# A change to a kernel

A Trainium2 kernel in Tile for eight cores. Each change is traced through the code before it is run; then its result is given, and at the end why.

## The inputs

From the reference program:

~~~python
D_MODEL = 1024
BATCH = 1
SEQ = 256
DEPTH = 2
N_MIXERS = 2
N_HEADS = 16
HEAD_DIM = D_MODEL // N_HEADS
MOBA_BLOCK = 256
MOBA_TOPK = 3
Q_CHUNK = 128
POOL_WINDOWS = (2, 4, 8, 16)
N_POOL_GROUPS = len(POOL_WINDOWS)
POOL_GROUP_DIM = D_MODEL // N_POOL_GROUPS
D_FF = ((8 * D_MODEL // 3 + 127) // 128) * 128
N_ATTN_LAYERS = (DEPTH + N_MIXERS - 1) // N_MIXERS
N_POOL_LAYERS = DEPTH // N_MIXERS
EPS = 1e-6
NEG = -1e30
kernel_name = "hybrid_moba_pool_macaron"
_drawn_inputs = setup_float32
def setup_float32(seed: int = 0) -> dict:
    key = jax.random.key(0)
    ks = jax.random.split(key, 11)
    f32 = jnp.float32
    x = jax.random.normal(ks[0], (BATCH, SEQ, D_MODEL), f32)
    ln_gains = 1.0 + 0.02 * jax.random.normal(ks[1], (DEPTH, 3, D_MODEL), f32)
    ffn_w_gate = jax.random.normal(ks[2], (DEPTH, 2, D_MODEL, D_FF), f32) * D_MODEL ** -0.5
    ffn_w_up = jax.random.normal(ks[3], (DEPTH, 2, D_MODEL, D_FF), f32) * D_MODEL ** -0.5
    ffn_w_down = jax.random.normal(ks[4], (DEPTH, 2, D_FF, D_MODEL), f32) * D_FF ** -0.5
    attn_w_qkv = jax.random.normal(ks[5], (N_ATTN_LAYERS, D_MODEL, 3 * D_MODEL), f32) * D_MODEL ** -0.5
    attn_w_o = jax.random.normal(ks[6], (N_ATTN_LAYERS, D_MODEL, D_MODEL), f32) * D_MODEL ** -0.5
    pool_w = jax.random.normal(ks[7], (N_POOL_LAYERS, N_POOL_GROUPS, POOL_GROUP_DIM, POOL_GROUP_DIM), f32) * POOL_GROUP_DIM ** -0.5
    pool_scale = 1.0 + 0.1 * jax.random.normal(ks[8], (N_POOL_LAYERS, D_MODEL), f32)
    final_gain = 1.0 + 0.02 * jax.random.normal(ks[9], (D_MODEL,), f32)
    return {"x": x, "ln_gains": ln_gains, "ffn_w_gate": ffn_w_gate, "ffn_w_up": ffn_w_up,
            "ffn_w_down": ffn_w_down, "attn_w_qkv": attn_w_qkv, "attn_w_o": attn_w_o,
            "pool_w": pool_w, "pool_scale": pool_scale, "final_gain": final_gain}
def setup_float32(seed=0):
    import zlib
    import numpy as np
    out = dict(_drawn_inputs(seed))
    spreads = {}
    factors = {}
    for name, (base, spread) in spreads.items():
        noise = np.random.default_rng([zlib.crc32(name.encode()), seed]).standard_normal(out[name].shape)
        drawn = base * np.exp(spread * noise) if base else spread * noise
        out[name] = __import__('jax').numpy.asarray(drawn.astype(out[name].dtype))
    for name, factor in factors.items():
        out[name] = (out[name] * factor).astype(out[name].dtype)
    return out
def setup_inputs():
    return {k: jnp.asarray(v).astype(jnp.bfloat16) for k, v in setup_float32(0).items()}
~~~

## The kernel

This version passes the check below.

~~~python
import numpy as np
from concourse import mybir
import concourse.bass as bass
AX = ("core_a", "core_b", "hbm")
D, S, DFF, F = 1024, 256, 2816, 352
EPS = 1e-6
BF = mybir.dt.bfloat16
FP = mybir.dt.float32
ACT = mybir.ActivationFunctionType
ALU = mybir.AluOpType
ENG = mybir.EngineType
def input_shard_spec():
    return {
        "ffn_w_gate": (None, None, None, AX),
        "ffn_w_up": (None, None, None, AX),
        "ffn_w_down": (None, None, AX, None),
        "attn_w_o": (None, None, AX),
        "pool_w": (None, ("core_a", "core_b"), None, "hbm"),
        "pool_scale": (None, AX),
        "final_gain": (AX,),
    }
def _alibi_table():
    q = np.arange(128)[:, None]
    k = np.arange(256)[None, :]
    dist = 128 + q - k
    t = np.zeros((8, 128, 2, 256), np.float32)
    for c in range(8):
        for i in range(2):
            slope = np.float32(2.0 ** (-8.0 * (2 * c + i + 1) / 16))
            t[c, :, i, :] = np.where(dist >= 0, -8 * slope * dist.astype(np.float32), np.float32(-8e30))
    return t
def _pool_table(np_bf):
    t = np.arange(128)[:, None]
    tp = np.arange(128)[None, :]
    out = np.zeros((8, 128, 3, 128), np.float32)
    for c in range(8):
        w = (2, 4, 8, 16)[c // 2]
        d = tp - t
        inwin = (d >= 0) & (d < w)
        out[c, :, 0, :] = np.where(inwin, 1.0 / np.minimum(tp + 1, w), 0.0) - (d == 0)
        out[c, :, 1, :] = np.where(inwin, 1.0 / w, 0.0) - (d == 0)
        d2 = d + 128
        out[c, :, 2, :] = np.where((d2 >= 0) & (d2 < w), 1.0 / w, 0.0)
    return out.astype(np_bf)
def kernel(tc, ins, outs):
    nc = tc.nc
    np_bf = mybir.dt.np(BF) if hasattr(mybir.dt, "np") else None
    if np_bf is None:
        import ml_dtypes
        np_bf = ml_dtypes.bfloat16
    ident_np = np.eye(128, dtype=np.float32)
    t_alibi = nc.inline_tensor(_alibi_table(), name="alibi_tab")
    t_pool = nc.inline_tensor(_pool_table(np_bf), name="pool_tab")
    t_idb = nc.inline_tensor(np.concatenate([ident_np, 0.5 * ident_np], 1).astype(np_bf), name="ident_tab")
    t_idf = nc.inline_tensor(ident_np, name="identf_tab")
    out = outs[0]
    with tc.sbuf_pool(name="sb", bufs=1) as sb, tc.psum_pool(name="ps", bufs=1) as ps:
        cnt = [0]
        ROT = dict(snd=3, s=1, pr=2, dgs=2, ptb=2, o=2, sq=2, xg=4, res=4, resg=4, dg=2, rb=4, gs=2, sl=2, s2=2, a=2,
                   ms=4, vb=2, rc=4, ot=2, sf=2, junk=2, ssrow=4)
        def T(shape, dt, nm):
            cnt[0] += 1
            if nm in ROT:
                return sb.tile(shape, dt, name=f"{nm}_{cnt[0]}", tag=nm, bufs=ROT[nm])
            return sb.tile(shape, dt, name=f"{nm}_{cnt[0]}")
        def P(shape, tag, dt=FP, bufs=1):
            cnt[0] += 1
            return ps.tile(shape, dt, name=f"p{tag}_{cnt[0]}", tag=tag, bufs=bufs)
        idb = T([128, 256], BF, "idb")
        idf = T([128, 128], FP, "idf")
        ident, halfid = idb[:, 0:128], idb[:, 128:256]
        onesf = T([128, 128], FP, "onesf")
        onesb = T([128, 1], BF, "onesb")
        mhalf = T([128, 1], FP, "mhalf")
        ones8 = T([8, 128], BF, "ones8")
        ones1 = T([1, 128], BF, "ones1")
        xt = [T([128, 1024], BF, "xt") for _ in range(2)]
        x0 = [T([128, 8, 128], BF, "x0") for _ in range(2)]
        g0row = T([8, 128], BF, "g0row")
        g0 = T([128, 8], FP, "g0")
        sqj = T([128, 1024], BF, "sqj")
        grow = T([6, 128], BF, "grow")
        prow = T([1, 128], BF, "prow")
        wz = T([128, 512], BF, "wz")
        warm = T([128, 1], FP, "warm")
        gfrow = T([1, 128], BF, "gfrow")
        gcol = T([128, 8], FP, "gcol")
        psg = T([128, 1], FP, "psg")
        pscol = T([128, 1], FP, "pscol")
        gfb = T([128, 128], FP, "gfb")
        alibi = T([128, 2, 256], FP, "alibi")
        pmat = T([128, 3, 128], BF, "pmat")
        wg = [T([128, 8, 384], BF, f"wg{f}") for f in range(4)]
        wu = [T([128, 8, 384], BF, f"wu{f}") for f in range(4)]
        wd = [T([128, 3, 1024], BF, f"wd{f}") for f in range(4)]
        wqkv = T([128, 8, 3, 128], BF, "wqkv")
        wo = T([128, 8, 128], BF, "wo")
        wpool = T([128, 2, 128], BF, "wpool")
        RX = [x0] + [[T([128, 8, 128], BF, f"rx{n}") for _ in range(2)] for n in range(1, 6)]
        RS = [None] + [[T([8, 128], BF, f"rs{n}") for _ in range(2)] for n in range(1, 6)]
        RA = [[T([128, 8, 128], BF, f"ra{n}") for _ in range(2)] for n in range(4)]
        RO = [T([128, 8, 128], BF, "ro") for _ in range(2)]
        RF = [T([128, 8, 65], FP, "rf") for _ in range(2)]
        recvs = [t[:] for g in RX[1:] + RS[1:] + RA for t in g] + [t[:] for t in RO + RF]
        nc.vector.memset(wz[:], 0.0)
        nc.vector.memset(mhalf[:], -0.5)
        dma = nc.sync.dma_start
        dma(out=xt[0][:], in_=ins["x"][0, 0:128, :])
        nc.scalar.dma_start(out=idb[:], in_=t_idb[:, :])
        nc.scalar.dma_start(out=g0row[:], in_=ins["ln_gains"][0, 0].rearrange("(k p) -> k p", k=8))
        nc.scalar.activation(out=warm[:], in_=mhalf[:], func=ACT.Silu)
        def ffn_loads(f):
            l, i = f // 2, f % 2
            g = ins["ffn_w_gate"][l, i].rearrange("(k p) f -> p k f", p=128)
            u = ins["ffn_w_up"][l, i].rearrange("(k p) f -> p k f", p=128)
            r = []
            for w, src in ((wg[f], g), (wu[f], u)):
                for q in range(4):
                    r.append((w[:, 2 * q:2 * q + 2, 0:F], src[:, 2 * q:2 * q + 2, :]))
            for kt in range(3):
                n = 128 if kt < 2 else 96
                r.append((wd[f][0:n, kt, :], ins["ffn_w_down"][l, i, kt * 128:kt * 128 + n, :]))
            return r
        lq = ffn_loads(0)
        for d, src in lq[0:4]:
            dma(out=d, in_=src)
        dma(out=xt[1][:], in_=ins["x"][0, 128:256, :])
        for d, src in lq[4:]:
            dma(out=d, in_=src)
        pid = nc.sync.partition_id()
        dma(out=grow[:], in_=ins["ln_gains"][:, :, bass.ds(pid * 128, 128)].rearrange("l i f -> (l i) f"))
        wq_src = ins["attn_w_qkv"][0].rearrange("(k p) f -> p k f", p=128)
        lq = []
        for j in range(3):
            for q in range(2):
                lq.append((wqkv[:, 4 * q:4 * q + 4, j, :], wq_src[:, 4 * q:4 * q + 4, bass.ds(pid * 128 + j * 1024, 128)]))
        lq.append((alibi[:], t_alibi[bass.ds(pid, 1)].rearrange("o p a b -> (o p) a b")))
        wo_src = ins["attn_w_o"][0].rearrange("(k p) f -> p k f", p=128)
        for q in range(2):
            lq.append((wo[:, 4 * q:4 * q + 4, :], wo_src[:, 4 * q:4 * q + 4, :]))
        lq += ffn_loads(1)
        lq.append((prow[:], ins["pool_scale"][:, :]))
        lq += ffn_loads(2)
        lq.append((wpool[:], ins["pool_w"][0, 0].rearrange("(k p) f -> p k f", p=128)))
        lq.append((pmat[:], t_pool[bass.ds(pid, 1)].rearrange("o p a b -> (o p) a b")))
        lq.append((gfrow[:], ins["final_gain"][:].unsqueeze(0)))
        lq += ffn_loads(3)
        sync_dep = mybir.DependencyInfo(mybir.DependencyClass.Sync, mybir.DependencyReason.DATA)
        last_mm = [None]
        for d, src in lq[:4]:
            dma(out=d, in_=src)
        lq = lq[4:]
        def pump(n=1):
            for _ in range(n):
                if lq:
                    d, src = lq.pop(0)
                    li = dma(out=d, in_=src)
                    if last_mm[0] is not None:
                        tc.add_manual_dep(li.ins, last_mm[0].ins.name, sync_dep, reason="paced load")
        nc.vector.memset(onesb[:], 1.0)
        nc.vector.memset(onesf[:], 1.0)
        nc.vector.memset(ones8[:], 1.0)
        nc.vector.memset(ones1[:], 1.0)
        for f in range(4):
            (nc.vector if f == 0 else nc.gpsimd).memset(wg[f][:, :, F:384], 0.0)
            (nc.vector if f == 0 else nc.gpsimd).memset(wu[f][:, :, F:384], 0.0)
        nc.vector.tensor_copy(out=idf[:], in_=ident)
        pid_pe = nc.tensor.partition_id()
        own = nc.tensor.snap(pid_pe * 128)
        grp2 = nc.tensor.snap((pid_pe // 2) * 2)
        groups = [list(range(8))]
        with tc.collective(replica_groups=groups, shared_outs=recvs, sems=36) as cc, \
                tc.manual_schedule(engines={ENG.PE, ENG.Activation, ENG.DVE, ENG.Pool}):
            sem_i = [0]
            def bcast(dst, src, **kw):
                s = cc.sems[sem_i[0]]
                sem_i[0] += 1
                inc = cc.remote_dma_broadcast_einops(dst, src, remote_sem=s, **kw)
                cc.wait_inc(s, inc, acquire=[dst])
            res = [None, None]
            resg = [None, None]
            rcol = [None, None]
            rbc = [None, None]
            sqt = [None, None]
            def square(h):
                sq = T([128, 128], BF, "sq")
                nc.scalar.activation(out=sq[:], in_=res[h][:], func=ACT.Square, scale=1.0 / 32)
                sqt[h] = sq
            def publish(n, h):
                p = P([1, 128], "m", bufs=2)
                nc.tensor.matmul(p[:], lhsT=onesb[:], rhs=sqt[h][:], start=True, stop=True)
                row = T([1, 128], BF, "ssrow")
                nc.vector.tensor_copy(out=row[:], in_=p[:])
                bcast(RS[n][h][:], row[:], repeat="R p f -> S (R p) f")
            def new_x(n, h, p, col, addg):
                xg = T([128, 128], BF, "xg")
                nc.vector.scalar_tensor_tensor(out=xg[:], in0=p, scalar=col, in1=addg, op0=ALU.mult, op1=ALU.add)
                bcast(RX[n][h][:], xg[:], repeat="R p f -> S p R f")
            def prep_resg(n, h):
                rg = T([128, 128], FP, "resg")
                nc.scalar.activation(out=rg[:], in_=res[h][:], func=ACT.Copy, scale=gcol[:, n:n + 1])
                resg[h] = rg
            def start_ss(h):
                ss = T([128, 1], FP, "ms")
                nc.scalar.activation(out=sqj[:], in_=xt[h][:], func=ACT.Square, scale=1.0 / 32, accum_out=ss[:])
                to_rstd(h, ss[:])
            def start_t(h):
                ps = []
                for q, tag in enumerate(("d2", "s", "m", "m")):
                    p = P([128, 2, 128], tag, dt=BF, bufs=2 if tag == "m" else 1)
                    for k in range(2):
                        c = (q * 2 + k) * 128
                        nc.tensor.transpose(p[:, k, :], xt[h][:, c:c + 128], ident)
                    ps.append(p)
                return ps
            def start_e(h, ps, both=False):
                for q, p in enumerate(ps):
                    if both and q >= 2:
                        for k in range(2):
                            nc.scalar.activation(out=x0[h][:, 2 * q + k, :], in_=p[:, k, :], func=ACT.Copy, scale=g0[:, 2 * q + k:2 * q + k + 1])
                    else:
                        nc.vector.tensor_tensor(out=x0[h][:, 2 * q:2 * q + 2, :], in0=p[:], in1=g0[:, 2 * q:2 * q + 2].unsqueeze(2).to_broadcast([128, 2, 128]), op=ALU.mult)
            def start_res(h):
                p = P([128, 128], "m", dt=BF, bufs=2)
                nc.tensor.transpose(p[:], xt[h][:, bass.ds(own, 128)], ident)
                r = T([128, 128], FP, "res")
                nc.vector.tensor_copy(out=r[:], in_=p[:])
                res[h] = r
            def to_rstd(h, src):
                v = T([128, 1], FP, "ms")
                nc.vector.tensor_scalar(out=v[:], in0=src, scalar1=EPS, scalar2=None, op0=ALU.add)
                rc = T([128, 1], FP, "rc")
                nc.gpsimd.tensor_tensor(out=rc[:], in0=v[:], in1=mhalf[:], op=ALU.pow)
                rcol[h] = rc
            def rstd(n, h):
                p = P([128, 1], "m", bufs=2)
                nc.tensor.matmul(p[:], lhsT=RS[n][h][:], rhs=onesb[0:8, :], start=True, stop=True)
                to_rstd(h, p[:])
            def rstd_b(h):
                p = P([128, 128], "m", bufs=2)
                nc.tensor.matmul(p[:], lhsT=rcol[h][:].to_broadcast([128, 128]), rhs=idf[:], start=True, stop=True)
                rb = T([128, 128], FP, "rb")
                nc.scalar.activation(out=rb[:], in_=p[:], func=ACT.Copy)
                rbc[h] = rb
            def ffn_gu(f, n, h, first=False):
                x = RX[n][h]
                G = P([128, 2, 128], "g")
                G2 = P([128, 4, 128], "d0")
                U = P([128, 2, 128], "u")
                U2 = P([128, 4, 128], "d1")
                a = T([128, 3, 128], BF, "a")
                gs = T([128, 3, 128], BF, "gs")
                sl = T([128, 3, 128], BF, "sl")
                s2 = T([128, 3, 128], BF, "s2")
                def mm(dst, w, m):
                    for k in range(8):
                        last_mm[0] = nc.tensor.matmul(dst, lhsT=w[:, k, m * 128:(m + 1) * 128], rhs=x[:, k, :], start=k == 0, stop=k == 7)
                def mm3(d01, d2, w, inner=None):
                    for k in range(8):
                        if inner and k == 4:
                            inner()
                        for m in range(3):
                            last_mm[0] = nc.tensor.matmul(d01[:, m, :] if m < 2 else d2[:, 0, :], lhsT=w[:, k, m * 128:(m + 1) * 128], rhs=x[:, k, :],
                                                          start=k == 0 and m != 1, stop=k == 7, skip_group_check=True)
                rb = lambda lo, hi: rbc[h][:].unsqueeze(1).to_broadcast([128, hi - lo, 128])
                def gate1(src, lo, hi):
                    nc.vector.tensor_tensor(out=gs[:, lo:hi, :], in0=src, in1=rb(lo, hi), op=ALU.mult)
                    nc.scalar.activation(out=sl[:, lo:hi, :], in_=gs[:, lo:hi, :], func=ACT.Silu)
                def gate2(lo, hi):
                    nc.vector.tensor_tensor(out=s2[:, lo:hi, :], in0=sl[:, lo:hi, :], in1=rb(lo, hi), op=ALU.mult)
                def hidden(src, lo, hi):
                    nc.vector.tensor_tensor(out=a[:, lo:hi, :], in0=src, in1=s2[:, lo:hi, :], op=ALU.mult)
                if first:
                    mm3(G, G2, wg[f], lambda: rstd_b(h))
                    gate1(G[:], 0, 2)
                    gate1(G2[:, 0:1, :], 2, 3)
                    gate2(0, 2)
                    gate2(2, 3)
                    yield
                    mm3(U, U2, wu[f])
                    hidden(U[:], 0, 2)
                    hidden(U2[:, 0:1, :], 2, 3)
                    yield a
                    return
                mm(G[:, 0, :], wg[f], 0)
                pump(2)
                yield
                mm(G[:, 1, :], wg[f], 1)
                rstd_b(h)
                gate1(G[:], 0, 2)
                yield
                mm(G2[:, 0, :], wg[f], 2)
                gate1(G2[:, 0:1, :], 2, 3)
                yield
                gate2(0, 2)
                mm(U[:, 0, :], wu[f], 0)
                gate2(2, 3)
                yield
                mm(U[:, 1, :], wu[f], 1)
                pump(3)
                hidden(U[:], 0, 2)
                yield
                mm(U2[:, 0, :], wu[f], 2)
                hidden(U2[:, 0:1, :], 2, 3)
                yield a
            def ffn_down(f, h, a, mid=None):
                snd = T([128, 8, 128], BF, "snd")
                for lo, hi, tag in ((0, 4, "d0"), (4, 6, "d1"), (6, 8, "d2")):
                    d = P([128, 4, 128], tag)
                    for kts in ((0, 1), (2,)) if lo == 0 else ((0, 1, 2),):
                        for j in range(lo, hi):
                            for kt in kts:
                                n = 128 if kt < 2 else 96
                                last_mm[0] = nc.tensor.matmul(d[:, j - lo, :], lhsT=wd[f][0:n, kt, j * 128:(j + 1) * 128], rhs=a[0:n, kt, :],
                                                              start=kt == 0 and j == lo, stop=kt == 2, skip_group_check=True)
                    if lo == 4:
                        nc.vector.tensor_copy(out=snd[:, 4:6, :], in_=d[:, 0:2, :])
                    else:
                        nc.scalar.activation(out=snd[:, lo:hi, :], in_=d[:, 0:hi - lo, :], func=ACT.Copy)
                    if lo == 4 and mid:
                        mid()
                bcast(RA[f][h][:], snd[:], rearrange="R P S F -> S P R F")
            def ffn_sum(f, n, h):
                p = P([128, 128], "s")
                for r in range(8):
                    nc.tensor.matmul(p[:], lhsT=halfid, rhs=RA[f][h][:, r, :], start=r == 0, stop=r == 7)
                new_x(n, h, p[:], gcol[:, n:n + 1], resg[h][:])
                r2 = T([128, 128], FP, "res")
                nc.vector.tensor_tensor(out=r2[:], in0=p[:], in1=res[h][:], op=ALU.add)
                res[h] = r2
                square(h)
            kT = T([128, 256], BF, "kT")
            vv = [T([128, 128], BF, "v") for _ in range(2)]
            qT = [T([128, 128], BF, "qT") for _ in range(2)]
            def attn_qkv(n, h):
                x = RX[n][h]
                pq = P([128, 3, 128], "g")
                def proj(j):
                    for k in range(8):
                        last_mm[0] = nc.tensor.matmul(pq[:, j, :], lhsT=wqkv[:, k, j, :], rhs=x[:, k, :], start=k == 0, stop=k == 7)
                proj(0)
                pump(2 + (1 - h))
                if h:
                    proj(1)
                rstd(n, h)
                if not h:
                    proj(1)
                for k in range(8):
                    last_mm[0] = nc.tensor.matmul(pq[:, 2, :], lhsT=x[:, k, :], rhs=wqkv[:, k, 2, :], start=k == 0, stop=k == 7)
                rstd_b(h)
                nc.vector.tensor_tensor(out=qT[h][:], in0=pq[:, 0, :], in1=rbc[h][:], op=ALU.mult)
                nc.vector.tensor_tensor(out=kT[:, h * 128:(h + 1) * 128], in0=pq[:, 1, :], in1=rbc[h][:], op=ALU.mult)
                nc.scalar.activation(out=vv[h][:], in_=pq[:, 2, :], func=ACT.Copy, scale=rcol[h][:])
            at = [{}, {}]
            def attn_scores(h):
                nk = 128 * (h + 1)
                s = T([128, 2, 256], FP, "s")
                nmx = T([128, 2], FP, "nmx")
                sm = T([128, 2], FP, "sm")
                rr = T([128, 2], FP, "rr")
                pr = T([128, 2, 256], BF, "pr")
                dgs = T([128, 2, 128], BF, "dgs")
                pss = []
                for i in range(2):
                    p = P([128, 256], "d%d" % i)
                    last_mm[0] = nc.tensor.matmul(p[:, 0:nk], lhsT=qT[h][64 * i:64 * i + 64, :], rhs=kT[64 * i:64 * i + 64, 0:nk], start=True, stop=True)
                    pss.append(p)
                for i in range(2):
                    nc.vector.tensor_tensor_reduce(out=s[:, i, 0:nk], in0=pss[i][:, 0:nk], in1=alibi[:, i, 256 - nk:256], scale=-0.125, scalar=3.0e38, op0=ALU.add, op1=ALU.min, accum_out=nmx[:, i:i + 1])
                    nc.scalar.activation(out=pr[:, i, 0:nk], in_=s[:, i, 0:nk], func=ACT.Exp, bias=nmx[:, i:i + 1], scale=-1.0, accum_out=sm[:, i:i + 1])
                for i in range(2):
                    nc.vector.reciprocal(out=rr[:, i:i + 1], in_=sm[:, i:i + 1])
                    nc.vector.tensor_scalar(out=dgs[:, i, :], in0=ident, scalar1=rr[:, i:i + 1], scalar2=None, op0=ALU.mult)
                at[h].update(pr=pr, dgs=dgs)
            def attn_pt(h):
                pr, dgs = at[h]["pr"], at[h]["dgs"]
                ptb = T([128, 4, 128], BF, "ptb")
                for i in range(2):
                    pt = P([128, 4, 128], "ug"[i])
                    for b in range(h + 1):
                        last_mm[0] = nc.tensor.matmul(pt[:, b, :], lhsT=pr[:, i, b * 128:(b + 1) * 128], rhs=dgs[:, i, :], start=True, stop=True)
                    if i:
                        nc.scalar.activation(out=ptb[:, 2 * i:2 * i + h + 1, :], in_=pt[:, 0:h + 1, :], func=ACT.Copy)
                    else:
                        nc.vector.tensor_copy(out=ptb[:, 2 * i:2 * i + h + 1, :], in_=pt[:, 0:h + 1, :])
                at[h].update(ptb=ptb)
            def attn_pv(h):
                ptb = at[h]["ptb"]
                po = P([128, 128], "s")
                for i in range(2):
                    for b in range(h + 1):
                        last_mm[0] = nc.tensor.matmul(po[64 * i:64 * i + 64, :], lhsT=vv[b][:, 64 * i:64 * i + 64], rhs=ptb[:, 2 * i + b, :], start=b == 0, stop=b == h)
                ot = T([128, 128], BF, "ot")
                nc.vector.tensor_copy(out=ot[:], in_=po[:])
                bcast(RO[h][:], ot[:], repeat="R p f -> S p R f")
            def attn_out(n, h):
                p = P([128, 128], "s")
                for k in range(8):
                    nc.tensor.matmul(p[:], lhsT=wo[:, k, :], rhs=RO[h][:, k, :], start=k == 0, stop=k == 7)
                new_x(n, h, p[:], gcol[:, n:n + 1], resg[h][:])
                r2 = T([128, 128], FP, "res")
                nc.vector.tensor_tensor(out=r2[:], in0=p[:], in1=res[h][:], op=ALU.add)
                res[h] = r2
                square(h)
            zz = [T([128, 128], BF, "z") for _ in range(2)]
            def pool_mix(n, h):
                x = RX[n][h]
                p = P([128, 128], "s")
                for k in range(2):
                    nc.tensor.matmul(p[:], lhsT=x[:, bass.ds(grp2 + k, 1), :].rearrange("p o f -> p (o f)"), rhs=wpool[:, k, :], start=k == 0, stop=k == 1)
                nc.scalar.activation(out=zz[h][:], in_=p[:], func=ACT.Copy, scale=rcol[h][:])
                p2 = P([128, 128], "s")
                nc.tensor.matmul(p2[:], lhsT=zz[h][:], rhs=pmat[:, h, :], start=True, stop=h == 0)
                if h:
                    nc.tensor.matmul(p2[:], lhsT=zz[0][:], rhs=pmat[:, 2, :], start=False, stop=True)
                new_x(n + 1, h, p2[:], psg[:], resg[h][:])
                r2 = T([128, 128], FP, "res")
                nc.vector.scalar_tensor_tensor(out=r2[:], in0=p2[:], scalar=pscol[:], in1=res[h][:], op0=ALU.mult, op1=ALU.add)
                res[h] = r2
                square(h)
            def last_down(f, h, a, mid=None):
                snd = T([128, 8, 128], BF, "snd")
                for lo, hi, tag in ((0, 4, "d0"), (4, 6, "d1"), (6, 8, "d2")):
                    d = P([128, 4, 128], tag)
                    for kt in range(3):
                        n = 128 if kt < 2 else 96
                        nc.tensor.matmul(d[:, 0:hi - lo, :].rearrange("p a b -> p (a b)"), lhsT=a[0:n, kt, :], rhs=wd[f][0:n, kt, lo * 128:hi * 128], start=kt == 0, stop=kt == 2)
                    if lo == 4:
                        nc.vector.tensor_copy(out=snd[:, lo:hi, :], in_=d[:, 0:hi - lo, :])
                    else:
                        nc.scalar.activation(out=snd[:, lo:hi, :], in_=d[:, 0:hi - lo, :], func=ACT.Copy)
                    if lo == 0 and mid:
                        mid()
                bcast(RA[f][h][:], snd[:], rearrange="R P S F -> S P R F")
            def last_sum(f, h):
                p = P([128, 128], "s")
                nc.tensor.matmul(p[:], lhsT=res[h][:], rhs=idf[:], start=True, stop=False)
                for r in range(8):
                    nc.tensor.matmul(p[:], lhsT=halfid, rhs=RA[f][h][:, r, :], start=False, stop=r == 7)
                sf = T([128, 65], FP, "sf")
                junk = T([128, 128], BF, "junk")
                nc.vector.tensor_tensor(out=sf[:, 0:64].bitcast(BF), in0=p[:], in1=gfb[:], op=ALU.mult)
                nc.scalar.activation(out=junk[:], in_=p[:], func=ACT.Square, accum_out=sf[:, 64:65])
                bcast(RF[h][:], sf[:], repeat="R p f -> S p R f")
            def last_norm(h):
                ms = T([128, 1], FP, "ms")
                v = T([128, 1], FP, "ms")
                rc = T([128, 1], FP, "rc")
                o = T([128, 1024], BF, "o")
                ss = RF[h][:, :, 64:65].rearrange("p r o -> p (r o)")
                xb = RF[h][:].rearrange("p r f -> p (r f)").bitcast(BF).rearrange("p (r f) -> p r f", r=8)
                nc.vector.tensor_reduce(out=ms[:], in_=ss, axis=mybir.AxisListType.X, op=ALU.add)
                nc.vector.tensor_scalar(out=v[:], in0=ms[:], scalar1=1.0 / D, scalar2=EPS, op0=ALU.mult, op1=ALU.add)
                nc.gpsimd.tensor_tensor(out=rc[:], in0=v[:], in1=mhalf[:], op=ALU.pow)
                ov = o[:].rearrange("p (r f) -> p r f", r=8)
                nc.vector.tensor_scalar(out=ov[:, 0:5], in0=xb[:, 0:5, 0:128], scalar1=rc[:], scalar2=None, op0=ALU.mult)
                nc.scalar.activation(out=ov[:, 5:8], in_=xb[:, 5:8, 0:128], func=ACT.Copy, scale=rc[:])
                dma(out=out[0, h * 128:(h + 1) * 128, :], in_=o[:])
            pw = P([128, 512], "u")
            for _ in range(7):
                nc.tensor.matmul(pw[:], lhsT=wz[:, 0:128], rhs=wz[:], start=True, stop=True)
            pt = P([128, 8], "m", dt=BF, bufs=2)
            nc.tensor.transpose(pt[:], g0row[:], ident[0:8, 0:8])
            nc.vector.tensor_copy(out=g0[:], in_=pt[:])
            start_ss(0)
            start_e(0, start_t(0))
            def gu(f, n, h, at=None, first=False):
                for i, a in enumerate(ffn_gu(f, n, h, first)):
                    if at and i in at:
                        at[i]()
                return a
            def gains():
                start_res(0)
                start_res(1)
                pt = P([128, 8], "m", dt=BF, bufs=2)
                nc.tensor.transpose(pt[:, 0:6], grow[:], ident[0:6, 0:6])
                nc.vector.tensor_copy(out=gcol[:, 0:6], in_=pt[:, 0:6])
                prep_resg(1, 0)
            hold = []
            def second():
                start_ss(1)
                hold.append(start_t(1))
            def warm_act(func):
                nc.scalar.activation(out=warm[:], in_=mhalf[:], func=func)
            a = gu(0, 0, 0, {0: second}, first=True)
            start_e(1, hold[0], both=True)
            ffn_down(0, 0, a)
            a = gu(0, 0, 1, {0: gains, 2: lambda: ffn_sum(0, 1, 0), 4: lambda: (publish(1, 0), prep_resg(1, 1)), 5: lambda: warm_act(ACT.Exp)})
            ffn_down(0, 1, a)
            prep_resg(2, 0)
            attn_qkv(1, 0)
            attn_scores(0)
            ffn_sum(0, 1, 1)
            attn_pt(0)
            attn_pv(0)
            pump(3)
            publish(1, 1)
            prep_resg(2, 1)
            attn_qkv(1, 1)
            attn_out(2, 0)
            attn_scores(1)
            warm_act(ACT.Silu)
            pump(3)
            publish(2, 0)
            prep_resg(3, 0)
            attn_pt(1)
            attn_pv(1)
            rstd(2, 0)
            pump(2)
            a = gu(1, 2, 0, {2: lambda: (attn_out(2, 1), prep_resg(3, 1)), 4: lambda: publish(2, 1)})
            ffn_down(1, 0, a, mid=lambda: rstd(2, 1))
            a = gu(1, 2, 1, {2: lambda: (ffn_sum(1, 3, 0), prep_resg(4, 0)), 4: lambda: publish(3, 0)})
            ffn_down(1, 1, a, mid=lambda: rstd(3, 0))
            a = gu(2, 3, 0, {2: lambda: (ffn_sum(1, 3, 1), prep_resg(4, 1)), 4: lambda: publish(3, 1)})
            ffn_down(2, 0, a, mid=lambda: rstd(3, 1))
            a = gu(2, 3, 1, {2: lambda: (ffn_sum(2, 4, 0), prep_resg(5, 0)), 4: lambda: publish(4, 0)})
            pt = P([128, 2], "m", dt=BF, bufs=2)
            nc.tensor.transpose(pt[:, 0:1], prow[:], ident[0:1, 0:1])
            nc.vector.tensor_copy(out=pscol[:], in_=pt[:, 0:1])
            nc.vector.tensor_tensor(out=psg[:], in0=pscol[:], in1=gcol[:, 5:6], op=ALU.mult)
            ffn_down(2, 1, a, mid=lambda: rstd(4, 0))
            pool_mix(4, 0)
            ffn_sum(2, 4, 1)
            publish(5, 0)
            pg = P([128, 128], "m", bufs=2)
            nc.tensor.matmul(pg[:], lhsT=ones1[:], rhs=gfrow[:], start=True, stop=True)
            nc.scalar.activation(out=gfb[:], in_=pg[:], func=ACT.Copy)
            prep_resg(5, 1)
            publish(4, 1)
            rstd(5, 0)
            a = gu(3, 5, 0, {1: lambda: rstd(4, 1), 3: lambda: pool_mix(4, 1), 4: lambda: publish(5, 1)})
            pump(99)
            last_down(3, 0, a, mid=lambda: rstd(5, 1))
            a = gu(3, 5, 1, {2: lambda: last_sum(3, 0)})
            last_down(3, 1, a)
            last_norm(0)
            last_sum(3, 1)
            last_norm(1)
~~~

## The check

Each version is built for the chip and then run in the instruction-level simulator with its race detector on. The run must end, and the outputs must be finite and agree with the reference within bounds. A version can fail by a data race, a semaphore race, a deadlock, NaN or inf, wrong values, a read of memory that it has not written, or a refusal by the build. The simulator fills memory that was never written with NaN and refuses most reads of bytes that still belong to an earlier tile. Tile gives a tile its slot at its first write; tiles of one tag take their slots in the order in which the code first writes them, while other ready work may be reordered; a deadlock over slots is found when the kernel is built.

## Change 1, to the kernel above

~~~diff
--- before.py
+++ after.py
@@ -297,10 +297,10 @@
                 gate2(2, 3)
                 yield
                 mm(U[:, 1, :], wu[f], 1)
-                pump(3)
                 hidden(U[:], 0, 2)
                 yield
                 mm(U2[:, 0, :], wu[f], 2)
+                pump(3)
                 hidden(U2[:, 0:1, :], 2, 3)
                 yield a
             def ffn_down(f, h, a, mid=None):
@@ -332,25 +332,25 @@
             kT = T([128, 256], BF, "kT")
             vv = [T([128, 128], BF, "v") for _ in range(2)]
             qT = [T([128, 128], BF, "qT") for _ in range(2)]
-            def attn_qkv(n, h):
+            def attn_qkv(n, h, before=None, inner=None):
                 x = RX[n][h]
-                pq = P([128, 3, 128], "g")
-                def proj(j):
+                pq, pk, pv = P([128, 128], "g"), P([128, 128], "d2"), P([128, 128], "u")
+                for j, p in enumerate((pq, pk)):
                     for k in range(8):
-                        last_mm[0] = nc.tensor.matmul(pq[:, j, :], lhsT=wqkv[:, k, j, :], rhs=x[:, k, :], start=k == 0, stop=k == 7)
-                proj(0)
-                pump(2 + (1 - h))
-                if h:
-                    proj(1)
-                rstd(n, h)
-                if not h:
-                    proj(1)
+                        last_mm[0] = nc.tensor.matmul(p[:], lhsT=wqkv[:, k, j, :], rhs=x[:, k, :], start=k == 0, stop=k == 7)
+                    if j == 0 and before:
+                        before()
+                if inner:
+                    inner()
+                else:
+                    rstd_b(h)
                 for k in range(8):
-                    last_mm[0] = nc.tensor.matmul(pq[:, 2, :], lhsT=x[:, k, :], rhs=wqkv[:, k, 2, :], start=k == 0, stop=k == 7)
-                rstd_b(h)
-                nc.vector.tensor_tensor(out=qT[h][:], in0=pq[:, 0, :], in1=rbc[h][:], op=ALU.mult)
-                nc.vector.tensor_tensor(out=kT[:, h * 128:(h + 1) * 128], in0=pq[:, 1, :], in1=rbc[h][:], op=ALU.mult)
-                nc.scalar.activation(out=vv[h][:], in_=pq[:, 2, :], func=ACT.Copy, scale=rcol[h][:])
+                    last_mm[0] = nc.tensor.matmul(pv[:], lhsT=x[:, k, :], rhs=wqkv[:, k, 2, :], start=k == 0, stop=k == 7)
+                if inner:
+                    rstd_b(h)
+                nc.vector.tensor_tensor(out=qT[h][:], in0=pq[:], in1=rbc[h][:], op=ALU.mult)
+                nc.vector.tensor_tensor(out=kT[:, h * 128:(h + 1) * 128], in0=pk[:], in1=rbc[h][:], op=ALU.mult)
+                nc.scalar.activation(out=vv[h][:], in_=pv[:], func=ACT.Copy, scale=rcol[h][:])
             at = [{}, {}]
             def attn_scores(h):
                 nk = 128 * (h + 1)
@@ -368,10 +368,12 @@
                 for i in range(2):
                     nc.vector.tensor_tensor_reduce(out=s[:, i, 0:nk], in0=pss[i][:, 0:nk], in1=alibi[:, i, 256 - nk:256], scale=-0.125, scalar=3.0e38, op0=ALU.add, op1=ALU.min, accum_out=nmx[:, i:i + 1])
                     nc.scalar.activation(out=pr[:, i, 0:nk], in_=s[:, i, 0:nk], func=ACT.Exp, bias=nmx[:, i:i + 1], scale=-1.0, accum_out=sm[:, i:i + 1])
+                at[h].update(pr=pr, dgs=dgs, sm=sm, rr=rr)
+            def attn_norm(h):
+                sm, rr, dgs = at[h]["sm"], at[h]["rr"], at[h]["dgs"]
                 for i in range(2):
                     nc.vector.reciprocal(out=rr[:, i:i + 1], in_=sm[:, i:i + 1])
                     nc.vector.tensor_scalar(out=dgs[:, i, :], in0=ident, scalar1=rr[:, i:i + 1], scalar2=None, op0=ALU.mult)
-                at[h].update(pr=pr, dgs=dgs)
             def attn_pt(h):
                 pr, dgs = at[h]["pr"], at[h]["dgs"]
                 ptb = T([128, 4, 128], BF, "ptb")
@@ -379,7 +381,7 @@
                     pt = P([128, 4, 128], "ug"[i])
                     for b in range(h + 1):
                         last_mm[0] = nc.tensor.matmul(pt[:, b, :], lhsT=pr[:, i, b * 128:(b + 1) * 128], rhs=dgs[:, i, :], start=True, stop=True)
-                    if i:
+                    if i and not h:
                         nc.scalar.activation(out=ptb[:, 2 * i:2 * i + h + 1, :], in_=pt[:, 0:h + 1, :], func=ACT.Copy)
                     else:
                         nc.vector.tensor_copy(out=ptb[:, 2 * i:2 * i + h + 1, :], in_=pt[:, 0:h + 1, :])
@@ -486,30 +488,27 @@
             start_e(1, hold[0], both=True)
             ffn_down(0, 0, a)
             a = gu(0, 0, 1, {0: gains, 2: lambda: ffn_sum(0, 1, 0), 4: lambda: (publish(1, 0), prep_resg(1, 1)), 5: lambda: warm_act(ACT.Exp)})
-            ffn_down(0, 1, a)
+            ffn_down(0, 1, a, mid=lambda: rstd(1, 0))
             prep_resg(2, 0)
-            attn_qkv(1, 0)
+            attn_qkv(1, 0, before=lambda: pump(3))
             attn_scores(0)
             ffn_sum(0, 1, 1)
+            attn_norm(0)
             attn_pt(0)
+            publish(1, 1)
             attn_pv(0)
             pump(3)
-            publish(1, 1)
             prep_resg(2, 1)
-            attn_qkv(1, 1)
-            attn_out(2, 0)
+            attn_qkv(1, 1, inner=lambda: (rstd(1, 1), attn_out(2, 0), pump(2)))
             attn_scores(1)
             warm_act(ACT.Silu)
+            publish(2, 0)
+            attn_norm(1)
+            prep_resg(3, 0)
             pump(3)
-            publish(2, 0)
-            prep_resg(3, 0)
-            attn_pt(1)
-            attn_pv(1)
-            rstd(2, 0)
-            pump(2)
-            a = gu(1, 2, 0, {2: lambda: (attn_out(2, 1), prep_resg(3, 1)), 4: lambda: publish(2, 1)})
-            ffn_down(1, 0, a, mid=lambda: rstd(2, 1))
-            a = gu(1, 2, 1, {2: lambda: (ffn_sum(1, 3, 0), prep_resg(4, 0)), 4: lambda: publish(3, 0)})
+            a = gu(1, 2, 0, {0: lambda: (attn_pt(1), rstd(2, 0)), 1: lambda: attn_pv(1), 4: lambda: (attn_out(2, 1), prep_resg(3, 1)), 5: lambda: publish(2, 1)})
+            ffn_down(1, 0, a)
+            a = gu(1, 2, 1, {0: lambda: rstd(2, 1), 2: lambda: (ffn_sum(1, 3, 0), prep_resg(4, 0)), 4: lambda: publish(3, 0)})
             ffn_down(1, 1, a, mid=lambda: rstd(3, 0))
             a = gu(2, 3, 0, {2: lambda: (ffn_sum(1, 3, 1), prep_resg(4, 1)), 4: lambda: publish(3, 1)})
             ffn_down(2, 0, a, mid=lambda: rstd(3, 1))
~~~

### Trace

1. The hunks, in order.
 - `ffn_gu`: `pump(3)` moves from after the U[:,1] matmuls to after the U2 matmuls.
 - `attn_qkv`: the one PSUM tile on "g" becomes three, on "g", "d2" and "u". `rstd(1, 1)` and the pumps move to the callbacks `before` and `inner`.
 - `attn_scores`: splits, with reciprocal and `dgs` now in `attn_norm`. `sm` and `rr` travel in `at[h]`.
 - `attn_pt`: for h=1 the second evacuation goes to Vector. Its tags stay `"ug"[i]`.
 - Main sequence: `rstd(1, 0)` goes into `ffn_down(0,1)`, `publish` calls move, `attn_out(2,0)` goes inside the second `attn_qkv`, and `attn_pt(1)`, `rstd(2,0)`, `attn_pv(1)` and `attn_out(2,1)` go inside `gu(1, 2, 0)`. `rstd(2,1)` moves to yield 0 of the next `gu`. Pump counts change.

2. PSUM budget. Tags d0, d1, d2, g, u and s have one slot each and "m" has two, 8 banks in all. The largest tile is [128,4,128] fp32 = 2048 bytes, one bank. No tag is added, so space closes.

3. `attn_qkv(1,0)`. Is `rcol[0]` set before `rstd_b(0)`? `ffn_down(0, 1, a, mid=lambda: rstd(1, 0))` sets it, and `publish(1,0)` was traced at yield 4 of the preceding `gu`. The "d2" tile of that `ffn_down` is written after mid and fully read by the snd copy, so pk can follow it. pq follows G, read by gate1; pv follows U, read by hidden. Three separate banks also keep the groups apart: per the Trainium skill's PSUM page, a first matmul clears has_written over its whole bank. This call closes.

4. `attn_scores(0)`, `ffn_sum(0,1,1)`, `attn_norm(0)`, `attn_pt(0)`. pss use d0 and d1, already evacuated by snd copies. `ffn_sum` takes "s" and its readers follow directly. `dgs` is written in `attn_norm(0)` before `attn_pt(0)` reads it. pt on "u" follows pv, read by the vv activation; pt on "g" follows pq, read by the qT operation. All these readers precede the new writes in program order. `publish(1,1)` follows `ffn_sum(0,1,1)`, whose `square(1)` supplies sqt[1]. Clean.

5. `attn_qkv(1,1, inner=...)`. pq on "g" and pk on "d2" are live while inner runs `rstd(1,1)` on "m" and `attn_out(2,0)` on "s". These tags do not meet. `RO[0]` was sent by `attn_pv(0)`, and `resg[0]` comes from `prep_resg(2,0)`. `rcol[1]` is set in inner before `rstd_b(1)`. vv scales by that same rcol. This closes as well.

6. The yields of the non-first `ffn_gu`, counted by `enumerate`:
 - 0: after `mm(G[:, 0, :], wg[f], 0)` and `pump(2)`
 - 1: after G[:,1], `rstd_b` and gate1(G)
 - 2: after G2
 - 3: after gate2 and U[:,0]
 - 4: after U[:,1] and hidden
 - 5: after U2

7. What does yield 0 of `gu(1, 2, 0, ...)` run? `attn_pt(1)`, then `rstd(2, 0)`. Inside `attn_pt`, i=0 takes "u". The ffn tile U has been declared but not written, and a slot comes only at first write, so pt takes "u" after pv. For i=1, `pt = P([128, 4, 128], "ug"[i])` takes "g". G already holds "g" by its eight G[:,0] matmuls. Could G be finished by then? Its remaining accesses are `mm(G[:, 1, :], wg[f], 1)` and `gate1(G[:], 0, 2)`, both after yield 0. "g" has bufs=1.

8. Could another order rescue it? PE is among the engines of `tc.manual_schedule(engines={ENG.PE, ...})`, so its instructions keep code order: G[:,0], the two "u" pt matmuls, the two "g" pt matmuls, the rstd matmul, then G[:,1]. The "g" pt matmul waits for release of G. That release waits for the G[:,1] matmuls, behind it on PE, and for gate1, which also needs `rstd_b(0)` behind it on PE. This is a cycle over the single slot, with no dependence on timing. Before the change, `attn_pt(1)` came wholly before `gu`, so pt's copy released "g" first.

9. The other callbacks there. `attn_pv(1)` and `attn_out(2,1)` use "s" in sequence, each with its reader in the same function. `rstd(2,0)` precedes `rstd_b(0)`. `publish(2,1)` at 5 precedes `rstd(2,1)` at yield 0 of the next `gu`, and `rstd_b(1)` follows it.

10. Pump counts. After the first four loads, lq holds 2 wqkv + 1 alibi + 2 wo + 11 for f=1 = 16 entries before prow. Pumps before `gu(1,2,0)` are now 5+3+3+2+3 = 16, where the old code had 5+3+3+2+3+2 = 18. So f=1 is fully loaded, exactly. From prow on the list is 1+11+1+1+1+11 = 26.

11. Is each later weight loaded in time? Four gu calls pump 20, which is 15 entries up to gfrow and 5 of f=3. In `gu(3,5,0)`, `pump(2)` brings f=3 to 7. Its entries 1-4 are wg and 5-8 are wu, so entry 8, wu[3][:, 6:8, 0:352], is not issued when `mm(U[:, 0, :], wu[f], 0)` reaches k=6. The `pump(3)` comes after U2. The old count was 7+2 = 9, which covered it. The read therefore precedes any write of these bytes: a second fault, later in the program.

12. Weighing. The slot cycle on "g" in step 8 holds on every schedule and is found while the kernel is built, before any simulated read. The unwritten wu[3] chunk of step 11 would need a build that completes. The forecast is a deadlock over the "g" slot.

Verdict before the run: it deadlocks (chance of passing: 2 in 100).

### Result

The version deadlocked.

~~~text
concourse.bass_interp.DeadlockException: Deadlock detected!
Tile pg_199_744 (needed by I-745, InstMatmult from kernel.py::383) is waiting for a slot of tag 'g' of pool 'ps' (bufs=1); all of that tag's slots are held by pg_189_721.
If the tiles on a line above must be live at the same time, raise bufs= for their tag or give some of them another tag.
Core 0, ins I-746, InstMatmult from kernel.py::383 deadlocked waiting for instruction I-745, InstMatmult from kernel.py::383 to start in instruction I-746
Core 0, ins I-747, InstTensorCopy from kernel.py::387 deadlocked waiting for instruction I-746, InstMatmult from kernel.py::383 to complete in instruction I-747
Core 0, ins I-747, InstTensorCopy from kernel.py::387 deadlocked waiting for instruction I-745, InstMatmult from kernel.py::383 to complete in instruction I-747
Core 0, ins I-749, InstMatmult from kernel.py::237 deadlocked waiting for instruction I-746, InstMatmult from kernel.py::383 to start in instruction I-749
Core 0, ins I-751, InstTensorScalarPtr from kernel.py::231 deadlocked waiting for instruction I-749, InstMatmult from kernel.py::237 to complete in instruction I-751
Core 0, ins I-751, InstTensorScalarPtr from kernel.py::231 deadlocked waiting for instruction I-747, InstTensorCopy from kernel.py::387 to start in instruction I-751
Core 0, ins I-753, InstTensorTensor from kernel.py::233 deadlocked waiting for instruction I-751, InstTensorScalarPtr from kernel.py::231 to complete in instruction I-753
Core 0, ins I-754, InstMatmult from kernel.py::257 deadlocked waiting for instruction I-749, InstMatmult from kernel.py::237 to start in instruction I-754
Core 0, ins I-755, InstMatmult from kernel.py::257 deadlocked waiting for instruction I-754, InstMatmult from kernel.py::257 to start in instruction I-755
Core 0, ins I-756, InstMatmult from kernel.py::257 deadlocked waiting for instruction I-755, InstMatmult 
~~~

## Trying a fix

Steps 7 and 8 found it: I-745, line 383, needs pg_199_744 on `g` while pg_189_721 holds it, and I-754, line 257, queues behind. The pt tile needs a bank free at yield 0, such as `d2`. Step 11's hidden shortage needs `pump(5)`.

~~~diff
--- before.py
+++ after.py
@@ -379,5 +379,5 @@
                 ptb = T([128, 4, 128], BF, "ptb")
                 for i in range(2):
-                    pt = P([128, 4, 128], "ug"[i])
+                    pt = P([128, 4, 128], ("u", "d2")[i])
                     for b in range(h + 1):
                         last_mm[0] = nc.tensor.matmul(pt[:, b, :], lhsT=pr[:, i, b * 128:(b + 1) * 128], rhs=dgs[:, i, :], start=True, stop=True)
@@ -506,5 +506,5 @@
             attn_norm(1)
             prep_resg(3, 0)
-            pump(3)
+            pump(5)
             a = gu(1, 2, 0, {0: lambda: (attn_pt(1), rstd(2, 0)), 1: lambda: attn_pv(1), 4: lambda: (attn_out(2, 1), prep_resg(3, 1)), 5: lambda: publish(2, 1)})
             ffn_down(1, 0, a)
~~~

On `d2`, pt follows pk, which the kT operation has read, and its copy precedes the next pk or `ffn_down`, so G keeps `g` without a cycle. PSUM stays at 8 banks. Two more pumps bring the f=3 loads to 9 of 11 before the U matmuls of `gu(3, 5, 0)`, covering all wu[3] entries. The remaining risk is a fault in the other moved callbacks, hidden by the deadlock; their slots and order appear sound. Chance of passing: 90 in 100.

The patched version passed the check.

The run confirms that the two edits together pass the check, though the patched version was not run on a chip. It does not test `pump(5)` alone. The patch cures the slot cycle and keeps the callbacks. It also moves the second tile of `attn_pt(0)`, which had no cycle. The shortage of step 11 is one load, so `pump(4)` would have covered wu[3] too; `pump(5)` restores the old total of 18. Putting the `pump(3)` of `ffn_gu` back would not mend it, because its old place also comes after the U[:,0] and U[:,1] matmuls that read the missing chunk.

## Why change 1 failed

The deciding rule is that tag "g" has `bufs=1` and a tile keeps its slot until its last access has run. It comes from the code and the message. Before the change, `attn_pt(1)` stood before `gu(1, 2, 0)`, so its copy had freed "g" before G was written.

The second rule concerns the loads: a weight must be pumped before the matmul that reads it is traced. Before the change, two more loads were pumped ahead of `gu(1, 2, 0)`, and they covered all of wu[3] before U[:,0] of f=3.

On a chip. The build stops while the instructions are being ordered, so no program exists and nothing reaches a chip.

The trace in hindsight. The forecast was right. Step 7 decided it, by finding `attn_pt(1)` between the two writes of G on a one-slot tag, and step 8 closed the cycle through PE order. One detail of step 1 is false: `attn_out(2,1)` was already inside `gu(1, 2, 0)`, at yield 2, and the change only moves it to yield 4. Nothing later rests on that detail. The recount agrees with steps 10 and 11. The second fault stands in the code, but no run showed it alone: the failing version stopped at the build, and the patched version already had `pump(5)`. The result settles that the "u" tile was not the blocker.

To carry over. When a call is moved into a callback inside a half-finished block, compare the PSUM tags that it writes with the one-slot tiles which that block has already written and not finished. Where pump counts change as well, recount the loads issued before each weight's first read.
